# A change to a kernel

A Trainium2 kernel in raw Bass for eight cores. Each change is traced through the code before it is run; then its result is given, and at the end why.

## The inputs

From the reference program:

~~~python
D_MODEL = 1024
BATCH = 8
SEQ = 2048
DEPTH = 4
DEC_BATCH = 8
DEC_SEQ = 64
PAST_LEN = 1024
CHUNK = 64
D_MIX = D_MODEL
D_POOL = D_MIX // 2
D_CONV = D_MIX - D_POOL
POOL_WINDOWS = (2, 4, 8, 16)
N_POOL_GROUPS = len(POOL_WINDOWS)
POOL_GROUP = D_POOL // N_POOL_GROUPS
POOL_STATE = max(POOL_WINDOWS) - 1
N_CONV_HEADS = 8
CONV_HEAD = D_CONV // N_CONV_HEADS
CONV_WIDTH = 3
D_FF = ((8 * D_MODEL // 3 + 127) // 128) * 128
D_IN = D_POOL + 3 * D_CONV
EPS = 1e-6
kernel_name = "hybrid_pool_shortconv_streaming_encoder_step"
def setup_inputs(seed: int = 0) -> dict:
    key = jax.random.key(seed)
    ks = jax.random.split(key, 24)
    f32 = jnp.float32
    def nrm(k, shape, scale):
        return jax.random.normal(k, shape, f32) * scale
    def gain(k, shape):
        return 1.0 + 0.02 * jax.random.normal(k, shape, f32)
    return {
        "x_prompt": nrm(ks[0], (BATCH, SEQ, D_MODEL), 1.0),
        "x_sample": nrm(ks[1], (DEC_BATCH, DEC_SEQ, D_MODEL), 1.0),
        "state_pool": nrm(ks[2], (DEPTH, DEC_BATCH, POOL_STATE, D_POOL), 1.0),
        "state_conv": nrm(ks[3], (DEPTH, DEC_BATCH, CONV_WIDTH - 1, D_CONV), 1.0),
        "state_ffn_conv": nrm(ks[4], (DEPTH, DEC_BATCH, CONV_WIDTH - 1, 2 * D_FF), 1.0),
        "w_in": nrm(ks[5], (DEPTH, D_MODEL, D_IN), D_MODEL ** -0.5),
        "pool_mix": nrm(ks[6], (DEPTH, N_POOL_GROUPS, POOL_GROUP, POOL_GROUP), POOL_GROUP ** -0.5),
        "pool_scale": gain(ks[7], (DEPTH, D_POOL)),
        "conv_w": nrm(ks[8], (DEPTH, CONV_WIDTH, D_CONV), CONV_WIDTH ** -0.5),
        "g_pool_out": gain(ks[9], (DEPTH, D_POOL)),
        "g_conv_out": gain(ks[10], (DEPTH, D_CONV)),
        "w_out": nrm(ks[11], (DEPTH, D_MIX, D_MODEL), D_MIX ** -0.5),
        "g_pre_mix": gain(ks[12], (DEPTH, D_MODEL)),
        "g_post_mix": gain(ks[13], (DEPTH, D_MODEL)),
        "g_pre_ffn": gain(ks[14], (DEPTH, D_MODEL)),
        "g_post_ffn": gain(ks[15], (DEPTH, D_MODEL)),
        "w_up": nrm(ks[16], (DEPTH, D_MODEL, 2 * D_FF), D_MODEL ** -0.5),
        "ffn_conv_w": nrm(ks[17], (DEPTH, CONV_WIDTH, 2 * D_FF), CONV_WIDTH ** -0.5),
        "w_down": nrm(ks[18], (DEPTH, D_FF, D_MODEL), D_FF ** -0.5),
        "g_final": gain(ks[19], (D_MODEL,)),
    }
~~~

## The kernel

This version passes the check below. Parts that the changes do not touch are left out, as marked.

~~~python
import numpy as np
from contextlib import ExitStack
import concourse.bass as bass
import concourse.mybir as mybir
from concourse.bass_utils import run_bass_kernel_spmd
F32 = mybir.dt.float32
BF16 = mybir.dt.bfloat16
ALU = mybir.AluOpType
AF = mybir.ActivationFunctionType
PE, ACT, DVE, POOL, SP = "pe", "act", "dve", "pool", "sp"
COMPUTE = (PE, ACT, DVE, POOL)
ENGINES = (PE, ACT, DVE, POOL, SP)
NCORES = 8
L = 4
D = 1024
KT = 8
DFF = 2816
NPAIR = 22
SEQ = 2048
DSEQ = 64
EPS = 1e-6
UNIT = 2048
# ... lines 23 to 28 stand in the diff
PBANK = 512
H0 = 32
NB0 = 1152
PR1 = 896
S1 = 912
NB1 = 976
class Buf:
    def __init__(self, name, t, width, psum=False):
        self.name = name
        self.t = t
        self.width = width
        self.recs = []
        self.psum = psum
# ... lines 42 to 45 left out
        self.eng = eng
# ... lines 47 to 49 left out
        self.kind = kind
        self.cost = cost
        self.group = group
        self.after = after
# ... lines 54 to 61 left out
class Item:
    __slots__ = ("eng", "ops", "cost", "prio", "succ", "need", "ready", "kind", "idx")
    def __init__(self, eng, kind, prio):
        self.eng = eng
        self.ops = []
        self.cost = 0.0
        self.prio = prio
        self.succ = []
        self.need = 0
        self.ready = 0.0
        self.kind = kind
        self.idx = 0
# ... lines 74 to 79 stand in the diff
        self.group = None
        self.ngroup = 0
    def begin(self):
        self.ngroup += 1
        self.group = self.ngroup
    def end(self):
        self.group = None
    def op(self, eng, fn, reads=(), writes=(), dma=False, cost=0.1, kind=None, after=()):
        o = Op(eng, fn, dma, kind, cost, self.group, list(after), len(self.ops))
        deps = {}
        def span(b, lo, hi):
            assert 0 <= lo < hi <= b.width, (b.name, lo, hi, b.width)
            if b.psum:
                return lo // PBANK * PBANK, (hi + PBANK - 1) // PBANK * PBANK
            return lo, hi
        rd = [(b,) + span(b, lo, hi) for (b, lo, hi) in reads]
        wr = [(b,) + span(b, lo, hi) for (b, lo, hi) in writes]
        for (b, lo, hi) in rd:
            for (l2, h2, k2, o2) in b.recs:
                if l2 < hi and lo < h2 and (k2 == "w" or (b.psum and o2.eng != eng)):
                    deps[o2.seq] = o2
        for (b, lo, hi) in wr:
            for (l2, h2, k2, o2) in b.recs:
                if l2 < hi and lo < h2:
                    deps[o2.seq] = o2
        for (b, lo, hi) in wr:
            b.recs = [r for r in b.recs if not (lo <= r[0] and r[1] <= hi)]
            b.recs.append((lo, hi, "w", o))
        for (b, lo, hi) in rd:
            b.recs.append((lo, hi, "r", o))
        o.deps = list(deps.values())
        self.ops.append(o)
        return o
    def schedule(self):
        items, by_group, of = [], {}, {}
# ... lines 115 to 125 left out
        for it in items:
            pre = {}
            for o in it.ops:
                for d in o.deps:
                    pre[of[d.seq].idx] = True
                for d in o.after:
                    pre[of[d.seq].idx] = True
            pre.pop(it.idx, None)
            it.need = len(pre)
            for k in pre:
                items[k].succ.append(it)
# ... lines 137 to 143 stand in the diff
        cand = {}
# ... lines 145 to 152 stand in the diff
                    if it.kind == "w" and len(recent) >= 2:
                        s = max(s, recent[-2] - 1.5)
                    c = it.cost
                    if e == ACT and it.kind in ("silu", "root") and it.kind != table:
                        c += 1.4
                    if best is None or s + (0.02 if e == PE else 0.5 * c) < b_start:
                        best, b_start = it, s
                cand[e] = (best, b_start)
            stale = set()
            e = min((x for x in ENGINES if cand[x][0] is not None), key=lambda x: cand[x][1])
            it, s = cand[e]
            queue[e].remove(it)
            streams[e] += it.ops
            left -= 1
            stale.add(e)
            if it.ops[0].is_dma:
# ... lines 169 to 189 stand in the diff
                if e == ACT and it.kind in ("silu", "root"):
                    if it.kind != table:
                        c += 1.4
                    table = it.kind
                free[e] = s + c
                done = s + c
                lat = self.LAT[e]
# ... lines 197 to 203 stand in the diff
    def resolve(self):
        hist = {e: [] for e in (ACT, POOL, SP)}
        for e in ENGINES:
            for k, o in enumerate(self.streams[e]):
                o.pos = k
                if o.is_dma:
                    h = hist[e]
# ... lines 211 to 216 left out
        for e in ENGINES:
            for o in self.streams[e]:
                last = {}
                for d in o.deps:
                    if d.is_dma:
                        o.waits.append(d)
# ... lines 223 to 226 left out
                for d in last.values():
                    assert d.eng != e or d.pos < o.pos
                    d.signal = True
                    o.waits.append(d)
                if o.dma_prev is not None:
                    o.waits.append(o.dma_prev)
# ... lines 233 to 238 left out
    def emit(self, sems):
        tl = sems["tl"]
        dsem = sems["dma"]
        def run_stream(e, h):
            waited = {}
            for o in self.streams[e]:
                need = {}
                for d in o.waits:
                    if d.is_dma:
                        key = ("dma", d.eng, d.dma_sem)
                        val = d.dma_val
                        sem = dsem[d.eng][d.dma_sem]
                    else:
                        key = ("tl", d.eng)
                        val = d.count
                        sem = tl[d.eng]
# ... lines 255 to 263 left out
                if o.is_dma:
                    ins.then_inc(dsem[o.eng][o.dma_sem], 16)
                elif o.signal:
                    ins.then_inc(tl[o.eng], 1)
# ... lines 268 to 274 left out
class V:
    def __init__(self, b, off, n, dt, p=128):
        self.b = b
        self.off = off
        self.n = n
        self.dt = dt
        self.p = p
        if dt == F32:
            assert off + n <= b.width, (b.name, off, n, b.width)
            self.base = b.t[0:p, off:off + n]
        else:
            assert n % 2 == 0 and off + n // 2 <= b.width, (b.name, off, n, b.width)
            self.base = b.t[0:p, off:off + n // 2].bitcast(BF16)
    def ap(self, lo, hi):
        assert 0 <= lo < hi <= self.n, (self.b.name, lo, hi, self.n)
        return self.base[:, lo:hi]
    def r(self, lo, hi):
        assert 0 <= lo < hi <= self.n, (self.b.name, lo, hi, self.n)
        if self.dt == F32:
            return (self.b, self.off + lo, self.off + hi)
        return (self.b, self.off + lo // 2, self.off + (hi + 1) // 2)
    def rows(self, p):
        return self if p == self.p else V(self.b, self.off, self.n, self.dt, p)
def _fm(vec):
    return np.ascontiguousarray(vec.reshape(-1, 128).T)
def _unit(w, cols):
    k = w.shape[0] // 128
    u = w[:, cols].reshape(k, 128, len(cols)).transpose(1, 0, 2)
# ... lines 303 to 309 stand in the diff
    tab += [("d", i) for i in range(NPAIR // 2)]
    return tab
def pack_weights(w_in, w_out, w_up, w_down):
    tab = unit_table()
    out = np.empty((L, len(tab), 128, UNIT), np.float32)
    r = lambda base, j: np.arange(base + 128 * j, base + 128 * j + 128)
    for l in range(L):
        for q, (kind, i) in enumerate(tab):
# ... lines 318 to 339 left out
def build_nc():
    nc = bass.Bass("TRN2", target_bir_lowering=False)
    tab = unit_table()
    NU = len(tab)
    xp_d = nc.dram_tensor("xp", [SEQ, D], F32, kind="ExternalInput").ap()
    xs_d = nc.dram_tensor("xs", [DSEQ, D], F32, kind="ExternalInput").ap()
    stp_d = nc.dram_tensor("stp", [128, L * 4 * 15], F32, kind="ExternalInput").ap()
    stc_d = nc.dram_tensor("stc", [128, L * 4 * 2], F32, kind="ExternalInput").ap()
    stf_d = nc.dram_tensor("stf", [128, L * 44 * 4], F32, kind="ExternalInput").ap()
    vec_d = nc.dram_tensor("vecs", [128, NV], F32, kind="ExternalInput").ap()
    gain_d = nc.dram_tensor("gains", [L * 4 + 1, D], F32, kind="ExternalInput").ap()
    wts_d = nc.dram_tensor("wts", [L, NU, 128, UNIT], F32, kind="ExternalInput").ap()
    pm_d = nc.dram_tensor("pm", [L, 128, 512], F32, kind="ExternalInput").ap()
    yp_d = nc.dram_tensor("yp", [SEQ, D], F32, kind="ExternalOutput").ap()
    ys_d = nc.dram_tensor("ys", [DSEQ, D], F32, kind="ExternalOutput").ap()
# ... lines 355 to 357 left out
    G_PREM, G_POSTM, G_PREF, G_POSTF, G_FIN = 0, 1, 2, 3, 4 * L
    HW = H0 + NB0
    es = ExitStack()
    with es:
        def sbuf(name, n32):
            t = es.enter_context(nc.sbuf_tensor("sb_" + name, [128, n32], F32))
            return Buf(name, t, n32)
# ... lines 365 to 367 left out
        b_g = sbuf("g", 2 * D)
        b_pm = sbuf("pm", 256)
        b_vec = sbuf("vec", NV)
        b_stp = sbuf("stp", L * 4 * 15)
        b_stc = sbuf("stc", L * 4 * 2)
        b_cv = sbuf("cv", L * 4 * 15)
        b_cc = sbuf("cc", L * 4 * 2)
# ... lines 375 to 380 stand in the diff
        R_N = 4 * NB0 + NPAIR * NB0 // 2
        b_r = sbuf("r", R_N)
        pst = es.enter_context(nc.psum_tensor("psum_all", [128, 8 * PBANK], F32))
        b_ps = Buf("ps", pst, 8 * PBANK, psum=True)
        sems = {"tl": {e: es.enter_context(nc.semaphore("tl_" + e)) for e in COMPUTE},
                "dma": {e: [es.enter_context(nc.semaphore("d_%s_%d" % (e, i))) for i in range(8)]
                        for e in (ACT, POOL, SP)}}
        P = Prog()
        xv = [V(b_x, i * D, D, F32) for i in range(9)]
        hv = [V(b_h, kt * HW // 2, HW, BF16) for kt in range(KT)]
        h3 = b_h.t[:, :].bitcast(BF16).rearrange("p (k c) -> p k c", k=KT)
        wslot = [V(b_w, s * UNIT // 2, UNIT, BF16) for s in range(NSLOT)]
        gv = {"post": V(b_g, 0, D, F32), "pre": V(b_g, D, D, F32), "tmp": V(b_tp, D, D, F32)}
        vec = V(b_vec, 0, NV, F32)
# ... lines 395 to 401 stand in the diff
        tmp = [V(b_tp, i * D, D, F32) for i in range(2)]
        junk = [V(b_tp, i * D, D, BF16) for i in range(2)]
        hst = [V(b_hs, i * 512, D, BF16) for i in range(2)]
        o = 0
        def take(n, cnt, dt=F32):
            nonlocal o
            w = n if dt == F32 else n // 2
            vs = [V(b_r, o + i * w, n, dt) for i in range(cnt)]
# ... lines 410 to 424 left out
        cat = [V(b_r, cat_off + kt * NB0 // 2, NB0, BF16) for kt in range(KT)]
        o = 0
        fa = take(NB0, 4)
        actv = take(NB0, NPAIR, BF16)
        assert o <= R_N, o
        def vcol(l, off):
            c = l * NV_L + off
# ... lines 432 to 445 stand in the diff
        def act_op(out_ap, out_rs, in_ap, in_rs, func, n, psum, scale=None, bias=None, accum=None, kind=None):
            kw = {}
            reads, writes = list(in_rs), list(out_rs)
            if scale is not None:
                if isinstance(scale, tuple):
                    kw["scale"] = scale[0]
                    reads.append(scale[1])
                else:
                    kw["scale"] = scale
            if bias is not None:
                kw["bias"] = bias[0]
                reads.append(bias[1])
            if accum is not None:
                kw["accum_out"] = accum[0]
                writes.append(accum[1])
            after = ()
            if kind is not None:
                after = order["root" if kind == "silu" else "silu"][-1:]
            ob = P.op(ACT, lambda h: h.activation(out=out_ap, in_=in_ap, func=func, **kw), reads=reads, writes=writes,
                      cost=t_act(n, psum, bias is not None or isinstance(scale, tuple)) + (0.19 if accum else 0.0),
                      kind=kind, after=after)
            if kind is not None:
                order[kind].append(ob)
        def act(out, in_, func, **kw):
            (ov, olo, ohi), (iv, ilo, ihi) = out, in_
            act_op(ov.ap(olo, ohi), [ov.r(olo, ohi)], iv.ap(ilo, ihi), [iv.r(ilo, ihi)], func, ihi - ilo, iv.b.psum, **kw)
        def tt(eng, out, in0, in1, op):
            (ov, olo, ohi), (av, alo, ahi), (bv, blo, bhi) = out, in0, in1
            oa, aa, ba = ov.ap(olo, ohi), av.ap(alo, ahi), bv.ap(blo, bhi)
            P.op(eng, lambda h: h.tensor_tensor(oa, aa, ba, op),
                 reads=[av.r(alo, ahi), bv.r(blo, bhi)], writes=[ov.r(olo, ohi)],
                 cost=t_dve(ohi - olo) if eng == DVE else t_pool(ohi - olo))
        def stt_op(oa, ors, aa, ars, scalar, ba, brs, op0, op1, n):
            reads = list(ars) + list(brs)
            if isinstance(scalar, tuple):
                sc = scalar[0]
                reads.append(scalar[1])
# ... lines 483 to 489 stand in the diff
                   bv.ap(blo, bhi), [bv.r(blo, bhi)], op0, op1, ohi - olo)
        def ts(out, in0, scalar, op):
            (ov, olo, ohi), (av, alo, ahi) = out, in0
            oa, aa = ov.ap(olo, ohi), av.ap(alo, ahi)
            sc, sr = scalar
            P.op(DVE, lambda h: h.tensor_scalar(oa, aa, sc, None, op), reads=[av.r(alo, ahi), sr],
                 writes=[ov.r(olo, ohi)], cost=0.12 + 0.0006 * (ohi - olo))
        def copy(eng, out_ap, out_r, in_ap, in_r):
            if eng == ACT:
                act_op(out_ap, [out_r], in_ap, [in_r], AF.Copy, 4, True)
            else:
                P.op(eng, lambda h: h.tensor_copy(out_ap, in_ap), reads=[in_r], writes=[out_r],
                     cost=0.3 if eng == POOL else 0.09)
        def vcopy(eng, out, in_):
            (ov, olo, ohi), (iv, ilo, ihi) = out, in_
            copy(eng, ov.ap(olo, ohi), ov.r(olo, ohi), iv.ap(ilo, ihi), iv.r(ilo, ihi))
        def memset(eng, out, val):
# ... lines 507 to 515 stand in the diff
                ring[0] += 1
            s = ring[0]
            ring[0] += n
            return [(s + i) % 8 for i in range(n)]
        memset(DVE, (ones128, 0, 128), 1.0 / 128)
        memset(DVE, (onesblk, 0, 128), 0.0)
        oa = onesblk.base[0:64, 0:64]
        P.op(DVE, lambda h: h.memset(oa, 1.0 / 64), writes=[onesblk.r(0, 128)])
        ob = onesblk.base[64:128, 64:128]
        P.op(DVE, lambda h: h.memset(ob, 1.0 / 64), writes=[onesblk.r(0, 128)])
        memset(DVE, (epsv, 0, 1), EPS)
        for g in range(4):
            w = 2 << g
# ... lines 529 to 541 stand in the diff
                done_upto = min(wstate["live"]) if wstate["live"] else wstate["used"]
                if q - NSLOT >= done_upto or (limit is not None and limit <= 0):
# ... lines 544 to 550 stand in the diff
        def next_unit(kind):
            q = wstate["used"]
            wstate["used"] += 1
            (_, ui) = wseq[q]
            assert tab[ui][0] == kind, (tab[ui], kind)
            wstate["live"].add(q)
            if wstate["issued"] <= q:
                issue_weights()
            assert wstate["issued"] > q
            return wslot[q % NSLOT], q
        def release(q):
            wstate["live"].discard(q)
            issue_weights()
        ss_ctr = [0]
        def ss_col(p):
            c = ss_ctr[0] % 32
# ... lines 567 to 606 stand in the diff
        def tiles_of(bi):
            ts_ = []
# ... lines 609 to 658 stand in the diff
                def z_mm(c, bank, j, ui, half):
                    ws = zu[j][ui][0]
                    a, n = H0 + c["a"], c["n"]
                    P.begin()
                    for kt in range(KT):
                        mm((bank, 0, n), (ws, kt * 256 + half * 128, kt * 256 + half * 128 + 128),
                           (hv[kt], a, a + n), kt == 0, kt == KT - 1)
# ... lines 666 to 668 left out
                def z_part(j, ci, i):
                    c = chunks[ci]
                    a, n = c["a"], c["n"]
                    lastc = ci == len(chunks) - 1
                    samp = bi == 1 and lastc
                    o15, o2 = (l * 4 + j) * 15, (l * 4 + j) * 2
                    v, cu = vb[j], cub[j]
# ... lines 676 to 695 left out
                    cur, off = v, 16
                    w = 2 << j
                    for k in range(j + 1):
                        sh = 1 << k
                        if k == j:
                            tt(POOL, (tf, 0, n), (cur, off, off + n), (cur, off - sh, off - sh + n), ALU.add)
                        else:
                            ext = w - 2 * sh
                            dst = Tk[k]
                            tt(POOL, (dst, 16 - ext, 16 + n), (cur, off - ext, off + n),
                               (cur, off - ext - sh, off + n - sh), ALU.add)
# ... lines 707 to 712 stand in the diff
                    bu = zbank(0)
                    z_mm(c, bu, j, 1, 0)
                    tt(DVE, (cu, 2, 2 + n), (bu, 0, n), (gc, 0, n), ALU.mult)
# ... lines 716 to 729 stand in the diff
                        e = 2 + (n if bi == 0 else PR1 - a)
                        copy(POOL, b_cc.t[:, o2:o2 + 2], (b_cc, o2, o2 + 2), cu.ap(e - 2, e), cu.r(e - 2, e))
                        if samp:
                            e = 16 + n
                            copy(POOL, b_stp.t[:, o15:o15 + 15], (b_stp, o15, o15 + 15), v.ap(e - 15, e),
                                 v.r(e - 15, e))
# ... lines 736 to 776 stand in the diff
                            a, p = t["a"], t["p"]
                            P.begin()
                            for kt in (2 * ui, 2 * ui + 1):
                                for hf in range(2):
                                    c0_ = (kt % 2) * D + hf * 512
                                    mm((banks[2 * pk + hf], 0, 512), (lhs[kt], a, a + p), (ws, c0_, c0_ + 512),
                                       kt == 0, kt == nk - 1)
                            P.end()
# ... lines 785 to 795 stand in the diff
                    P.op(DVE, lambda h, o_=hc_ap, i_=hs_ap: h.tensor_copy(o_, i_),
                         reads=[hv[kt].r(H0 + NB0 - 2, H0 + NB0) for kt in range(KT)],
                         writes=[(b_hc, l * KT, l * KT + KT)])
                else:
                    hc_ap = b_hc.t[:, l * KT:l * KT + KT].bitcast(BF16).rearrange("p (k c) -> p k c", c=2)
                    hd_ap = h3[:, :, H0 - 2:H0]
                    P.op(DVE, lambda h, o_=hd_ap, i_=hc_ap: h.tensor_copy(o_, i_),
# ... lines 803 to 809 stand in the diff
                    for kt in range(KT):
                        mm((bank, lo, lo + n), (ws, kt * 256 + t_ * 128, kt * 256 + t_ * 128 + 128),
                           (hv[kt], H0 + a, H0 + a + n), kt == 0, kt == KT - 1)
                    P.end()
                def conv(dst, pieces, jt, state, tail):
                    if state is not None:
# ... lines 816 to 867 left out
                def u_full(i, ws):
                    fs = []
                    for t_ in range(2):
# ... lines 871 to 885 left out
                            conv(f, pieces, jt, None, None)
                        else:
                            ks = take_banks(2, True)
                            base = ks[0] * PBANK
                            u_mm(ws, t_, banks[ks[0]], 0, -2, 512)
                            u_mm(ws, t_, banks[ks[1]], 0, 510, NB1 - 510)
# ... lines 892 to 905 stand in the diff
                if last_layer and bi == 1:
                    dma(SP, offn_d, b_uo.t[:, :], reads=[(b_uo, 0, b_uo.width)])
                    for (bp_, bs_, dd) in ((b_cv, b_stp, opool_d), (b_cc, b_stc, oconv_d)):
                        for s, bb in enumerate((bp_, bs_)):
                            dma(SP, dd[s], bb.t[:, :], reads=[(bb, 0, bb.width)])
                boundary = last_layer and bi == 0
                if boundary:
                    load_gain("tmp", G_PREM)
                du = [next_unit("d") for _ in range(NPAIR // 2)]
                waiting = []
                groups = [[t] for t in tiles[:-NLAST]] + [tiles[-NLAST:]]
# ... lines 917 to 934 stand in the diff
        P.resolve()
        run = P.emit(sems)
        with nc.Block() as block:
            @block.sync
            def _(h):
                run(SP, h)
            @block.scalar
            def _(h):
                run(ACT, h)
            @block.vector
            def _(h):
                run(DVE, h)
            @block.gpsimd
            def _(h):
                run(POOL, h)
            @block.tensor
            def _(h):
# ... lines 952 to 991 left out
        of = np.asarray(r["offn"]).reshape(128, L, 44, 2, 2)
# ... lines 993 to 997 left out
~~~

## The check

Each version is built for the chip and then run in the instruction-level simulator with its race detector on. The run must end, and the outputs must be finite and agree with the reference within bounds. A version can fail by a data race, a semaphore race, a deadlock, NaN or inf, wrong values, a read of memory that it has not written, or a refusal by the build. The simulator fills memory that was never written with NaN and refuses most reads of bytes that still belong to an earlier tile. The race detector takes semaphore waits and drains, with what follows from them, as order. Queue order serves between TensorE's matmuls and transposes, except in the row-tile case below; on another engine it does not order a compute instruction's write after an earlier compute instruction's read, whatever the distance. It also counts as data races, when nothing orders them, two engines on one PSUM bank and 32-partition quadrant, reads included; two matmuls from different row tiles of one tiling mode into one bank and quadrant; and two Pool instructions in which different Q7 cores both read or both write the same 16 partitions, the cores being counted from each operand's start partition. A wait on an engine's compute instruction covers its earlier compute instructions. Most reads of SBUF or PSUM bytes last written under another tensor's name are refused, padding included.

## Change 1, to the kernel above

~~~diff
--- before.py
+++ after.py
@@ -23,6 +23,7 @@
 NSLOT = 14
 NLEAD = 3
 NLAST = 2
+ZORDER = (3, 2, 1, 0)
 V_PSCALE, V_GPOOL, V_GCONV, V_CW, V_FW = 0, 4, 8, 12, 24
 NV_L = 156
 NV = L * NV_L
@@ -74,6 +75,7 @@
 class Prog:
     DMA_RING = 8
     LOOK = {PE: 24, ACT: 48, DVE: 48, POOL: 40, SP: 24}
+    PE_SLACK = 1.0
     LAT = {PE: 0.25, ACT: 0.12, DVE: 0.10, POOL: 0.12, SP: 0.0}
     def __init__(self):
         self.ops = []
@@ -137,7 +139,7 @@
         queue = {e: [it for it in items if it.eng == e] for e in ENGINES}
         free = {e: 0.0 for e in ENGINES}
         table = "none"
-        link = {"w": 0.0, "t": 0.0, "d": 0.0}
+        link = 0.0
         streams = {e: [] for e in ENGINES}
         recent = []
         left = len(items)
@@ -145,8 +147,12 @@
         stale = set(ENGINES)
         while left:
             for e in stale:
-                best, b_start = None, 0.0
+                best, b_start, held = None, 0.0, False
                 for it in queue[e][:self.LOOK[e]]:
+                    if it.kind == "f":
+                        if held:
+                            continue
+                        held = True
                     if it.need:
                         continue
                     s = max(free[e], it.ready)
@@ -169,21 +175,16 @@
                 free[e] = s + (0.62 if e == POOL else 0.15)
                 k = it.kind
                 if k == "w":
-                    b = max(s + 1.6, link["w"])
-                    link["w"] = b + 3.2
-                    done = b + 4.2
+                    link = max(s + 1.6, link) + 3.1
+                    done = link + 1.3
                     recent.append(done)
                     stale.add(POOL)
                 elif k == "t":
-                    b = max(s + 1.0, link["t"])
-                    dur = 2.6 if link["w"] > b else 1.5
-                    link["t"] = b + dur
-                    done = b + dur + 0.9
+                    link = max(s + 0.8, link) + 1.5
+                    done = link + 0.8
                 else:
-                    b = max(s + 1.4, link["d"])
-                    dur = it.cost * (1.7 if link["w"] > b else 1.0)
-                    link["d"] = b + dur
-                    done = b + dur + 1.2
+                    link = max(s + 1.4, link) + it.cost
+                    done = link + 1.2
                 lat = 0.08
             else:
                 c = it.cost + (0.0 if e == PE else 0.04)
@@ -197,7 +198,8 @@
             for t in it.succ:
                 t.need -= 1
                 own = t.eng == e and not it.ops[0].is_dma
-                t.ready = max(t.ready, done + ((0.0 if e == PE else 0.06) if own else lat))
+                slack = self.PE_SLACK if t.eng == PE and t.kind == "mix" and not own else 0.0
+                t.ready = max(t.ready, done + slack + ((0.0 if e == PE else 0.06) if own else lat))
                 if t.need == 0:
                     stale.add(t.eng)
         self.streams = streams
@@ -303,7 +305,7 @@
     return u.reshape(128, k * len(cols))
 def unit_table():
     tab = []
-    for j in range(4):
+    for j in ZORDER:
         tab += [("z", 2 * j), ("z", 2 * j + 1)]
     tab += [("o", i) for i in range(4)]
     tab += [("u", i) for i in range(NPAIR)]
@@ -375,6 +377,7 @@
         b_uo = sbuf("uo", L * 44 * 4)
         b_hc = sbuf("hc", L * KT)
         b_cst = sbuf("cst", 128 + 1 + 64 + 3)
+        b_id = sbuf("id", 64)
         b_ss = sbuf("ss", 32)
         b_tp = sbuf("tp", 2 * D)
         b_hs = sbuf("hs", 2 * 512)
@@ -395,7 +398,9 @@
         pmbuf = V(b_pm, 0, 512, BF16)
         ones128 = V(b_cst, 0, 128, BF16)
         onesblk = V(b_cst, 64, 128, BF16)
+        ident = V(b_id, 0, 128, BF16)
         epsv = V(b_cst, 128, 1, F32)
+        halfv = V(b_cst, 193, 1, F32)
         invc = [V(b_cst, 129 + 16 * g, 16, F32) for g in range(4)]
         banks = [V(b_ps, k * PBANK, PBANK, F32) for k in range(8)]
         bankpair = [V(b_ps, k * 2 * PBANK, 2 * PBANK, F32) for k in range(4)]
@@ -432,14 +437,15 @@
             return vec.ap(c, c + 1), vec.r(c, c + 1)
         def t_act(n, psum, ptr):
             return (0.165 if psum else 0.205) + 0.00084 * n + (0.1 if ptr else 0.0)
-        def t_dve(n):
-            return 0.08 + 0.05 * (n > 64) + 0.00113 * n
+        def t_dve(n, near=False):
+            return 0.15 if n <= 64 else (0.17 + 0.00163 * n if near else 0.17 + 0.00109 * n)
         def t_pool(n):
             return 0.2 if n <= 32 else 0.1 + 0.0023 * n
+        mixing = [False]
         def mm(out, lhsT, rhs, start, stop):
             (ov, olo, ohi), (lv, llo, lhi), (rv, rlo, rhi) = out, lhsT, rhs
             oa, la, ra = ov.rows(lhi - llo).ap(olo, ohi), lv.ap(llo, lhi), rv.ap(rlo, rhi)
-            P.op(PE, lambda h: h.matmul(oa, la, ra, start=start, stop=stop),
+            P.op(PE, lambda h: h.matmul(oa, la, ra, start=start, stop=stop), kind="mix" if mixing[0] else None,
                  reads=[lv.r(llo, lhi), rv.r(rlo, rhi)], writes=[ov.r(olo, ohi)],
                  cost=max(0.07, ((ohi - olo) / 2.4 + 2.5) / 1000))
         order = {"silu": [], "root": []}
@@ -483,7 +489,7 @@
             else:
                 sc = scalar
             P.op(DVE, lambda h: h.scalar_tensor_tensor(oa, aa, sc, ba, op0, op1), reads=reads, writes=list(ors),
-                 cost=t_dve(n))
+                 cost=t_dve(n, n <= 512 and not ars[0][0].psum))
         def stt(out, in0, scalar, in1, op0, op1):
             (ov, olo, ohi), (av, alo, ahi), (bv, blo, bhi) = out, in0, in1
             stt_op(ov.ap(olo, ohi), [ov.r(olo, ohi)], av.ap(alo, ahi), [av.r(alo, ahi)], scalar,
@@ -507,9 +513,9 @@
             (ov, olo, ohi) = out
             oa = ov.ap(olo, ohi)
             P.op(eng, lambda h: h.memset(oa, val), writes=[ov.r(olo, ohi)], cost=0.12)
-        def dma(eng, out_ap, in_ap, reads=(), writes=(), cost=2.0, kind="d"):
+        def dma(eng, out_ap, in_ap, reads=(), writes=(), cost=2.0, kind="d", after=()):
             P.op(eng, lambda h: h.dma_start(out=out_ap, in_=in_ap), reads=list(reads), writes=list(writes), dma=True,
-                 cost=cost, kind=kind)
+                 cost=cost, kind=kind, after=after)
         ring = [0]
         def take_banks(n, even=False):
             if even and ring[0] % 2:
@@ -529,13 +535,20 @@
             memset(DVE, (invc[g], 0, 16), 1.0)
             for t in range(min(w - 1, 16)):
                 memset(DVE, (invc[g], t, t + 1), float(w) / (t + 1))
+        memset(DVE, (ident, 0, 128), 1.0)
+        ida = ident.ap(0, 128)
+        P.op(POOL, lambda h: h.affine_select(ida, ida, [[1, 128]], ALU.is_equal, 0.0, base=0, channel_multiplier=-1),
+             reads=[ident.r(0, 128)], writes=[ident.r(0, 128)], cost=0.6)
         hz = h3[:, :, H0 - 2:H0]
         P.op(DVE, lambda h: h.memset(hz, 0.0), writes=[hv[kt].r(H0 - 2, H0) for kt in range(KT)])
-        def load_gain(slot, row):
+        def load_gain(slot, row, kind="d"):
             g = gv[slot]
-            dma(SP, g.ap(0, D), gain_d[row:row + 1, :].broadcast_to([128, D]), writes=[g.r(0, D)], cost=2.0)
+            dma(SP, g.ap(0, D), gain_d[row:row + 1, :].broadcast_to([128, D]), writes=[g.r(0, D)], cost=1.8,
+                kind=kind, after=turned)
         wseq = [(l, ui) for blk in range(2) for l in range(L) for ui in range(NU)]
         wstate = {"issued": 0, "used": 0, "live": set()}
+        turned = []
+        wgate = {}
         def issue_weights(limit=None):
             while wstate["issued"] < len(wseq):
                 q = wstate["issued"]
@@ -544,7 +557,7 @@
                     break
                 (l, ui) = wseq[q]
                 sv = wslot[q % NSLOT]
-                dma(POOL, sv.ap(0, UNIT), wts_d[l, ui], writes=[sv.r(0, UNIT)], kind="w")
+                dma(POOL, sv.ap(0, UNIT), wts_d[l, ui], reads=wgate.pop(q, ()), writes=[sv.r(0, UNIT)], kind="w" if q >= NSLOT else "f", cost=3.1, after=turned)
                 wstate["issued"] += 1
                 if limit is not None:
                     limit -= 1
@@ -567,40 +580,68 @@
             ss_ctr[0] += 1
             v = V(b_ss, c, 1, F32, p)
             return v.ap(0, 1), v.r(0, 1), v
-        def rstd_tok(src, p, jk):
+        def rstd_tok(src, p, used, eng=ACT):
             a1, r1, v1 = ss_col(p)
-            act((jk.rows(p), 0, D), src, AF.Square, accum=(a1, r1))
+            (sv, slo, shi) = src
+            if isinstance(used, V):
+                oj, rj, sj = used.rows(p).ap(0, D), [used.r(0, D)], sv.ap(slo, shi)
+            else:
+                (vs, lo) = used
+                w0, st = vs[0].off, vs[1].off - vs[0].off
+                oj = vs[0].b.t[0:p, w0:w0 + 8 * st].bitcast(BF16).rearrange("p (k c) -> p k c", k=8)[:, :, lo:lo + 128]
+                rj = [v.r(lo, lo + 128) for v in vs[:8]]
+                sj = sv.ap(slo, shi).rearrange("p (k c) -> p k c", k=8)
+            act_op(oj, rj, sj, [sv.r(slo, shi)], AF.Square, D, sv.b.psum, scale=1.0 / 32, accum=(a1, r1))
             a2, r2, v2 = ss_col(p)
+            if eng == POOL:
+                P.op(POOL, lambda h: h.tensor_scalar(a2, a1, EPS, -0.5, ALU.add, ALU.pow), reads=[r1], writes=[r2],
+                     cost=0.35)
+                return (a2, r2)
             ev = epsv.rows(p)
-            act((v2, 0, 1), (v1, 0, 1), AF.Ln, scale=1.0 / D, bias=(ev.ap(0, 1), ev.r(0, 1)), kind="root")
+            act((v2, 0, 1), (v1, 0, 1), AF.Ln, bias=(ev.ap(0, 1), ev.r(0, 1)), kind="root")
             act((v2, 0, 1), (v2, 0, 1), AF.Exp, scale=-0.5, kind="root")
             return (a2, r2)
         hst_ctr = [0]
-        def pre_tile(t, gslot):
+        def pre_tile(t, gslot, used, eng=ACT, pair=None):
             p = t["p"]
             x = xv[t["x"]].rows(p)
-            rs = rstd_tok((x, 0, D), p, junk[t["k"]])
-            hb = hst[hst_ctr[0] % 2].rows(p)
+            k = hst_ctr[0] % 2
             hst_ctr[0] += 1
+            hb = hst[k].rows(p)
+            rs = rstd_tok((x, 0, D), p, used, eng)
             stt((hb, 0, D), (x, 0, D), rs, (gv[gslot].rows(p), 0, D), ALU.mult, ALU.mult)
             a = H0 + t["a"]
-            src, dst = hb.ap(0, D), h3[:, :, a:a + p]
-            P.op(SP, lambda h: h.dma_start_transpose(out=dst, in_=src), reads=[hb.r(0, D)],
-                 writes=[hv[kt].r(a, a + p) for kt in range(KT)], dma=True, kind="t")
-        def final_tile(t, gslot, dst):
+            dst, wr = h3[:, :, a:a + p], [hv[kt].r(a, a + p) for kt in range(KT)]
+            if pair is not None:
+                mixing[0] = True
+                P.begin()
+                for kt in range(KT):
+                    mm((pair[kt // 4], kt % 4 * 128, kt % 4 * 128 + p), (hb, kt * 128, kt * 128 + 128), (ident.rows(p), 0, p),
+                       True, True)
+                P.end()
+                mixing[0] = False
+                o = pair[0].off
+                src = pst[:, o:o + 2 * PBANK].rearrange("p (k c) -> p k c", k=KT)[:, :, 0:p]
+                act_op(dst, wr, src, [(b_ps, o, o + 2 * PBANK)], AF.Copy, KT * p, True)
+                return
+            src = hb.ap(0, D)
+            turned.append(P.op(SP, lambda h: h.dma_start_transpose(out=dst, in_=src), reads=[hb.r(0, D)],
+                               writes=wr, dma=True, kind="t"))
+            del turned[:-1]
+        def final_tile(t, gslot, dst, used):
             p = t["p"]
             x = xv[t["x"]].rows(p)
-            rs = rstd_tok((x, 0, D), p, junk[t["k"]])
+            rs = rstd_tok((x, 0, D), p, used)
             stt((x, 0, D), (x, 0, D), rs, (gv[gslot].rows(p), 0, D), ALU.mult, ALU.mult)
             dma(SP, dst, x.ap(0, D), reads=[x.r(0, D)], cost=1.5)
         tmp_ctr = [0]
-        def post_tile(t, pk, add_eng, ntmp=2):
+        def post_tile(t, pk, used, add_eng, ntmp=2):
             p = t["p"]
             f = bankpair[pk].rows(p)
-            t["k"] = tmp_ctr[0] % ntmp
+            k = tmp_ctr[0] % ntmp
             tmp_ctr[0] += 1
-            rs = rstd_tok((f, 0, D), p, junk[t["k"]])
-            tv = tmp[t["k"]].rows(p)
+            rs = rstd_tok((f, 0, D), p, used)
+            tv = tmp[k].rows(p)
             stt((tv, 0, D), (f, 0, D), rs, (gv["post"].rows(p), 0, D), ALU.mult, ALU.mult)
             x = xv[t["x"]].rows(p)
             tt(add_eng, (x, 0, D), (x, 0, D), (tv, 0, D), ALU.add)
@@ -609,50 +650,60 @@
             n, t0 = (NB0, 0) if bi == 0 else (PR1, NB0)
             for i in range(n // 128):
                 a = t0 + 128 * i
-                ts_.append(dict(x=i, a=128 * i, p=128, k=i % 2, src=xp_d[a:a + 128, :], dst=yp_d[a:a + 128, :]))
+                ts_.append(dict(x=i, a=128 * i, p=128, src=xp_d[a:a + 128, :], dst=yp_d[a:a + 128, :]))
             if bi == 1:
-                ts_.append(dict(x=7, a=S1, p=64, k=0, src=xs_d[:, :], dst=ys_d[:, :]))
+                ts_.append(dict(x=7, a=S1, p=64, src=xs_d[:, :], dst=ys_d[:, :]))
             return ts_
-        def load_x(t):
+        def load_x(t, gate=(), kind="f"):
             x = xv[t["x"]].rows(t["p"])
-            dma(SP, x.ap(0, D), t["src"], writes=[x.r(0, D)], cost=1.6)
+            dma(SP, x.ap(0, D), t["src"], reads=gate, writes=[x.r(0, D)], cost=1.6, kind=kind)
         btiles = [tiles_of(0), tiles_of(1)]
-        load_x(btiles[0][0])
-        load_gain("pre", G_PREM)
+        first = btiles[0]
+        def xr(i):
+            return xv[i].r(0, 1)
+        def sr(i):
+            return wslot[i].r(0, 2)
+        load_x(first[0])
+        load_gain("pre", G_PREM, "f")
+        load_x(first[1])
+        load_x(first[2])
+        wgate.update({0: (xr(first[1]["x"]),), 4: (xr(first[4]["x"]),), 6: (xr(first[7]["x"]),)})
         issue_weights(2)
-        for t in btiles[0][1:3]:
+        dma(POOL, pmbuf.ap(0, 512), pm_d[0], writes=[pmbuf.r(0, 512)], cost=0.8, kind="f")
+        issue_weights(2)
+        dma(SP, vec.ap(0, NV), vec_d, writes=[vec.r(0, NV)], cost=1.0, kind="f")
+        load_x(first[3], (sr(2),))
+        for t in first[4:6]:
             load_x(t)
-        dma(POOL, pmbuf.ap(0, 512), pm_d[0], writes=[pmbuf.r(0, 512)], cost=0.8)
-        dma(SP, vec.ap(0, NV), vec_d, writes=[vec.r(0, NV)], cost=1.0)
+        issue_weights(2)
+        load_x(first[6], (sr(4),))
+        for t in first[7:]:
+            load_x(t)
+        for bb, dd in ((b_stp, stp_d), (b_stc, stc_d), (b_uo, stf_d)):
+            dma(SP, bb.t[:, :], dd, writes=[(bb, 0, bb.width)], cost=1.0, kind="f")
         v3 = b_vec.t[:, :].rearrange("p (l c) -> p l c", l=L)
         sg, sp_ = v3[:, :, V_GPOOL:V_GPOOL + 4], v3[:, :, V_PSCALE:V_PSCALE + 4]
-        for t in btiles[0][:3]:
-            pre_tile(t, "pre")
+        for i, t in enumerate(first[:3]):
+            pre_tile(t, "pre", junk[i % 2], ACT, [banks[2 * i], banks[2 * i + 1]])
         P.op(DVE, lambda h: h.tensor_tensor(sg, sg, sp_, ALU.mult), reads=[vec.r(0, NV)], writes=[vec.r(0, NV)])
-        late_pre = []
-        def first_loads():
-            issue_weights()
-            for t in btiles[0][3:]:
-                load_x(t)
-            for bb, dd in ((b_stp, stp_d), (b_stc, stc_d), (b_uo, stf_d)):
-                dma(SP, bb.t[:, :], dd, writes=[(bb, 0, bb.width)], cost=1.0)
-        late_pre += [(t, "pre") for t in btiles[0][3:]]
+        late_pre = [(t, "pre", True) for t in first[3:]]
         CH = [[dict(a=0, n=384), dict(a=384, n=384), dict(a=768, n=384)],
               [dict(a=0, n=512), dict(a=512, n=464)]]
-        started = False
         for bi in range(2):
             tiles = btiles[bi]
             chunks = CH[bi]
             nb = NB0 if bi == 0 else NB1
             for l in range(L):
                 last_layer = l == L - 1
-                zu = [[next_unit("z"), next_unit("z")] for j in range(4)]
+                zu = {j: [next_unit("z"), next_unit("z")] for j in ZORDER}
+                ou = [next_unit("o") for _ in range(4)]
                 if ring[0] % 2:
                     ring[0] += 1
                 zr = [(ring[0] + i) % 8 for i in range(8)]
                 zc = [0, 0, 0]
-                def zbank(kind, zr=zr, zc=zc):
-                    base, n = ((0, 4), (4, 2), (6, 2))[kind]
+                zlay = [((0, 4), (4, 2), (6, 2))]
+                def zbank(kind, zr=zr, zc=zc, zlay=zlay):
+                    base, n = zlay[0][kind]
                     k = zr[base + zc[kind] % n]
                     zc[kind] += 1
                     return banks[k]
@@ -707,6 +758,7 @@
                             cur, off = dst, 16
                     if bi == 0 and ci == 0:
                         tt(POOL, (tf, 0, 16), (tf, 0, 16), (invc[j], 0, 16), ALU.mult)
+                    stt((po, 0, n), (tf, 0, n), 1.0 / w, (v, 16, 16 + n), ALU.mult, ALU.subtract)
                     bg = zbank(0)
                     z_mm(c, bg, j, 0, 1)
                     act((gc, 0, n), (bg, 0, n), AF.Copy)
@@ -716,14 +768,13 @@
                     if samp:
                         q = 2 + S1 - 2 - a
                         copy(DVE, cu.ap(q, q + 2), cu.r(q, q + 2), b_stc.t[:, o2:o2 + 2], (b_stc, o2, o2 + 2))
-                    ts((cav, 0, n), (cu, 2, 2 + n), vcol(l, V_CW + 8 + j), ALU.mult)
+                    act((cav, 0, n), (cu, 2, 2 + n), AF.Copy, scale=vcol(l, V_CW + 8 + j))
                     bb = zbank(0)
                     z_mm(c, bb, j, 1, 1)
                     for k, sh in ((1, 1), (0, 2)):
                         stt((cav, 0, n), (cu, 2 - sh, 2 - sh + n), vcol(l, V_CW + 4 * k + j), (cav, 0, n),
                             ALU.mult, ALU.add)
                     tt(DVE, (cav, 0, n), (bb, 0, n), (cav, 0, n), ALU.mult)
-                    stt((po, 0, n), (tf, 0, n), 1.0 / w, (v, 16, 16 + n), ALU.mult, ALU.subtract)
                     if lastc:
                         e = 16 + (n if bi == 0 else PR1 - a)
                         copy(POOL, b_cv.t[:, o15:o15 + 15], (b_cv, o15, o15 + 15), v.ap(e - 15, e), v.r(e - 15, e))
@@ -736,41 +787,27 @@
                             e = 2 + n
                             copy(POOL, b_stc.t[:, o2:o2 + 2], (b_stc, o2, o2 + 2), cu.ap(e - 2, e), cu.r(e - 2, e))
                     bp = zbank(1)
+                    mixing[0] = True
                     mm((bp, 0, n), (pmbuf, j * 128, j * 128 + 128), (po, 0, n), True, True)
+                    mixing[0] = False
                     act((sp, 0, n), (bp, 0, n), AF.Square, scale=vcol(l, V_PSCALE + j))
                     act((sc, 0, n), (cav, 0, n), AF.Square)
                     b1 = zbank(2)
+                    mixing[0] = True
                     mm((b1, 0, n), (onesblk, 0, 128), (sc, 0, n), True, True)
+                    mixing[0] = False
                     act((rc, 0, n), (b1, 0, n), AF.Ln, bias=eps_b(), kind="root")
                     act((rc, 0, n), (rc, 0, n), AF.Exp, scale=-0.5, kind="root")
                     stt((cat[4 + j], a, a + n), (cav, 0, n), vcol(l, V_GCONV + j), (rc, 0, n), ALU.mult, ALU.mult)
                     b2 = zbank(2)
+                    mixing[0] = True
                     mm((b2, 0, n), (ones128, 0, 128), (sp, 0, n), True, True)
+                    mixing[0] = False
                     act((rp, 0, n), (b2, 0, n), AF.Ln, bias=eps_b(), kind="root")
                     act((rp, 0, n), (rp, 0, n), AF.Exp, scale=-0.5, kind="root")
                     stt((cat[j], a, a + n), (bp, 0, n), vcol(l, V_GPOOL + j), (rp, 0, n), ALU.mult, ALU.mult)
-                i = 0
-                for ci in range(len(chunks)):
-                    for j in range(4):
-                        z_part(j, ci, i)
-                        i += 1
-                        if not started:
-                            started = True
-                            first_loads()
-                        for _ in range(2):
-                            if late_pre:
-                                t, gs = late_pre.pop(0)
-                                pre_tile(t, gs)
-                        if ci == len(chunks) - 1:
-                            for (_, q) in zu[j]:
-                                release(q)
-                    if ci == 0:
-                        assert not late_pre
-                        load_gain("post", 4 * l + G_POSTM)
-                        load_gain("pre", 4 * l + G_PREF)
-                ring[0] = zr[0]
-                def tile_mm(ts_, lhs, nk, units, relq=None):
-                    pks = [take_banks(2, True)[0] // 2 for _ in ts_]
+                def tile_mm(ts_, lhs, nk, units, relq=None, pk=None):
+                    pks = [pk if pk is not None else take_banks(2, True)[0] // 2 for _ in ts_]
                     for ui in range(nk // 2):
                         ws, q = units[ui]
                         for t, pk in zip(ts_, pks):
@@ -785,11 +822,37 @@
                         if relq:
                             release(q)
                     return pks
-                ou = [next_unit("o") for _ in range(4)]
-                for ti, t in enumerate(tiles):
-                    pk, = tile_mm([t], cat, KT, ou, ti == len(tiles) - 1)
-                    post_tile(t, pk, POOL)
-                    pre_tile(t, "pre")
+                todo = list(tiles)
+                def out_tile(pk=None):
+                    t = todo.pop(0)
+                    pk, = tile_mm([t], cat, KT, ou, pk=pk)
+                    post_tile(t, pk, (cat, t["a"]), DVE if len(todo) < 2 else POOL)
+                    pre_tile(t, "pre", (cat, t["a"]), POOL)
+                i = 0
+                for ci in range(len(chunks)):
+                    lastc = ci == len(chunks) - 1
+                    if lastc:
+                        zlay[0] = ((0, 4), (4, 1), (5, 1))
+                    for j in ZORDER:
+                        z_part(j, ci, i)
+                        i += 1
+                        for _ in range(2):
+                            if late_pre:
+                                t, gs, te = late_pre.pop(0)
+                                pre_tile(t, gs, junk[len(late_pre) % 2], ACT, [zbank(0), zbank(0)] if te else None)
+                        if lastc:
+                            for (_, q) in zu[j]:
+                                release(q)
+                            out_tile(zr[6] // 2)
+                    if ci == 0:
+                        assert not late_pre
+                        load_gain("post", 4 * l + G_POSTM, "d" if bi or l else "f")
+                        load_gain("pre", 4 * l + G_PREF)
+                ring[0] = zr[0]
+                while todo:
+                    out_tile()
+                for (_, q) in ou:
+                    release(q)
                 if bi == 0:
                     hc_ap = b_hc.t[:, l * KT:l * KT + KT].bitcast(BF16).rearrange("p (k c) -> p k c", c=2)
                     hs_ap = h3[:, :, H0 + NB0 - 2:H0 + NB0]
@@ -803,7 +866,7 @@
                          reads=[(b_hc, l * KT, l * KT + KT)],
                          writes=[hv[kt].r(H0 - 2, H0) for kt in range(KT)])
                 if l + 1 < L or bi == 0:
-                    dma(POOL, pmbuf.ap(0, 512), pm_d[(l + 1) % L], writes=[pmbuf.r(0, 512)], cost=0.8)
+                    dma(POOL, pmbuf.ap(0, 512), pm_d[(l + 1) % L], writes=[pmbuf.r(0, 512)], cost=0.8, after=turned)
                 load_gain("post", 4 * l + G_POSTF)
                 def u_mm(ws, t_, bank, lo, a, n):
                     P.begin()
@@ -892,14 +955,15 @@
                             conv(f, [(0, 1, NB1, base)], jt, base + S1, base + PR1 - 78)
                         fs.append(f)
                     gate(i, fs[0], fs[1], 0, nb)
-                lead = [next_unit("u") for _ in range(NLEAD)]
+                nlead = NLEAD + bi
+                lead = [next_unit("u") for _ in range(nlead)]
                 for ci in range(len(ubound)):
-                    for i in range(NLEAD):
+                    for i in range(nlead):
                         u_lead(i, lead[i][0], ci)
                         if ci == len(ubound) - 1:
                             release(lead[i][1])
                 load_gain("pre", (4 * (l + 1) + G_PREM) if not last_layer else G_FIN)
-                for i in range(NLEAD, NPAIR):
+                for i in range(nlead, NPAIR):
                     ws, wq = next_unit("u")
                     u_full(i, ws)
                     release(wq)
@@ -917,18 +981,18 @@
                 for gi, grp in enumerate(groups):
                     pks = tile_mm(grp, actv, NPAIR, du, gi == len(groups) - 1)
                     for t, pk in zip(grp, pks):
-                        post_tile(t, pk, DVE, ntmp=1 if boundary else 2)
+                        post_tile(t, pk, (actv, t["a"]), DVE, ntmp=1 if boundary else 2)
                         if not last_layer:
-                            pre_tile(t, "pre")
+                            pre_tile(t, "pre", (actv, t["a"]))
                             continue
-                        final_tile(t, "pre", t["dst"])
+                        final_tile(t, "pre", t["dst"], (actv, t["a"]))
                         if boundary and t["x"] < len(btiles[1]):
-                            load_x(btiles[1][t["x"]])
-                            waiting.append((dict(btiles[1][t["x"]], k=0), "tmp"))
+                            load_x(btiles[1][t["x"]], kind="d")
+                            waiting.append((btiles[1][t["x"]], "tmp"))
                             if len(waiting) > 2:
-                                pre_tile(*waiting.pop(0))
+                                pre_tile(*waiting.pop(0), junk[0])
                 if boundary:
-                    late_pre += waiting
+                    late_pre += [(t, gs, False) for (t, gs) in waiting]
                     hz1 = h3[:, :, H0 + PR1:H0 + S1]
         assert wstate["used"] == len(wseq), (wstate, len(wseq))
         P.schedule()
~~~

### Trace

Step 1. Hunks in order.
- Constants: ZORDER (3,2,1,0) and PE_SLACK.
- Scheduler: a `held` rule for kind "f", one `link` scalar, and a slack for "mix" items. These set stream order only.
- `unit_table`: z units listed in ZORDER.
- Buffers: b_id (64 words), `ident`, `halfv` at b_cst word 193.
- Cost functions, kind on `mm`, and `after` on `dma`.
- Setup: identity by memset and `affine_select`; `load_gain` and weight DMAs get `after=turned`; `wgate` adds reads.
- `rstd_tok`, `pre_tile`, `final_tile`, `post_tile`: scratch now passed as `used`; optional PE transpose into a bank pair; optional Pool pow.
- Start loads: gated order. `late_pre` holds triples.
- Layer: `ou` taken early, `zlay`, stt for `po` moved up, cav scaled on ACT, out tiles interleaved with the last chunk.
- nlead = NLEAD + bi. Down phase: scratch in actv. Boundary: `junk[0]`, then `late_pre += [(t, gs, False) ...]`.

Step 2. Can the `held` rule stall the scheduler? The item of lowest index over all engines heads its queue and all its predecessors are earlier, so its `need` is 0. If it is "f", it is the first "f" seen. Progress is always possible. The `after` lists point to ops already created, so they add no cycle.

Step 3. Weights. `zu = {j: [...] for j in ZORDER}` consumes units 0,1 for j=3, 2,3 for j=2, and so on, which matches `for j in ZORDER: tab += [("z", 2*j), ("z", 2*j+1)]`; `pack_weights` uses the same table. Twelve units (8 z, 4 o) are live with NSLOT 14. At the start six are issued by the three calls of two. The request for q=6 calls `issue_weights()` with min(live)=0 and goes on through q=13. Slots suffice. With nlead 4 in block 1 there are 4 live u units, also within 14.

Step 4. Gates. wgate 0 reads x tile 1, loaded before; wgate 4 reads x tile 4, loaded before the third `issue_weights(2)`; load 3 reads slot 2, already written by q2; load 6 reads slot 4; wgate 6 reads x tile 7, loaded before q6 is issued. Each read has a writer earlier in program order.

Step 5. Identity. DVE writes 1.0 over 128 bf16 columns, then Pool keeps column minus partition equal to 0. Both name ident.r(0,128), so the write is followed by a tracked wait. `halfv` is within 196 words and is never read in the printed lines.

Step 6. PE transpose. The three first tiles take banks 0-1, 2-3, 4-5. Each of 8 matmuls writes 128 columns: kt 0..3 in the first bank, 4..7 in the second. All have start True, and nothing accumulates across them, so clearing written-bits harms nothing. The copy reads `pst[:, o:o+1024]` as (8,128). For the late tiles the pair is two calls of `zbank(0)`. The printed part shows bg, bu and bb, and a fourth draw lies in omitted lines. With four draws per part and two per tile the pair starts at an even position and is adjacent; the omitted draw is not visible, so this stays unproved but plausible.

Step 7. Interleaved out tiles. Last chunk: block 0 has a=768, block 1 has a=512. The four `out_tile(zr[6] // 2)` calls cover tokens 0..511. Cat columns 0..511 are written in earlier chunks for every j. The pre_tile then rewrites h columns 0..511, while `z_mm` reads from H0+768 or H0+512 up. Banks: zlay becomes 4+1+1, leaving zr[6], zr[7] free, an even pair since ring was made even. PSUM dependencies are tracked by bank in `span`. This closes.

Step 8. Scratch in cat or actv. The Square writes columns lo..lo+128 of the first eight views, after that tile's own matmuls read them; for the last group both tiles have finished their matmuls and each has its own columns. The strided view spans 8*576 words and `rj` names each piece. For p=64 the columns are 912..1039, inside NB0=1152, and no other tile of block 1 uses them. No fault.

Step 9. Scratch in b_tp. `tmp` and `junk` are V(b_tp, i*D, ...), and `gv["tmp"]` is V(b_tp, D, D, F32), words 1024..2047. So junk[1], words 1024..1535, lies on the first half of the "tmp" gain. Who uses junk[1] while that gain is live? In block 0's start the gain slot is "pre", so `junk[i % 2]` and `junk[len(late_pre) % 2]` are harmless. At the boundary `load_gain("tmp", G_PREM)` fills words 1024..2047, `ntmp=1` holds post_tile to tmp[0], and `pre_tile(*waiting.pop(0), junk[0])` avoids it. The old code forced the same with `dict(..., k=0)`.

Step 10. The rest of the boundary queue. Tiles x=0..7 are appended; after x=2 the length is 3 and tile 0 is popped; by x=7 tile 5 is popped; x=8 appends nothing. Tiles 6 and 7 remain and go to `late_pre` with "tmp". In block 1, layer 0, after the first `z_part`:
`t, gs, te = late_pre.pop(0)` leaves length 1, then `junk[len(late_pre) % 2]` is junk[1].
`rstd_tok` writes (x/32)^2 as 1024 bf16 values into words 1024..1535 of b_tp. The next op, `stt((hb,0,D),(x,0,D),rs,(gv[gslot]...,0,D))`, reads words 1024..2047 as the gain. Columns 0..511 now hold pairs of bf16 squares read as fp32, about 1e-3 instead of about 1. Tile 7 pops to length 0, uses junk[0], but reads the same ruined gain.

Step 11. Is the gain reloaded in between? The only `load_gain("tmp", ...)` stands under `if boundary:`, earlier in program order. No line restores it. Is it a race instead? Square writes junk[1].r and the stt reads gv["tmp"].r, both on Buf b_tp with overlapping words, so a dependency is recorded and waited for. The bytes are written, finite and under the same tensor name; the result is simply wrong. Tokens 1920..2047 of the prompt and all 64 sample tokens enter layer 0 with half their features near zero, which no later norm undoes.

Step 12. Remaining items. The moved `po` stt reads tf after its Pool correction and v, both earlier. The Pool `tensor_scalar` with pow has SBUF operands only, which suits an engine without PSUM access; the Trainium skill does not say whether pow is taken there. The ACT Copy with a column scale is SBUF to SBUF, within the scale operand that "ScalarE: Activation LUTs" describes as a per-partition pointer.

Step 13. Weighing. The fault of step 10 is met on every schedule, since overlaps follow program order. The unproved points (fourth bank draw, Pool pow) are only possible. The forecast is finite outputs that miss the reference in the last prompt tile and the sample.

Verdict before the run: it gives wrong values (chance of passing: 5 in 100).

### Result

The version was refused by the build.

~~~text
AssertionError: tensor_scalar on nc.gpsimd: op0=add and op1=pow must each be one of bypass, add, subtract, mult, max, min, is_equal, is_gt, is_ge, is_le, is_lt, the Pool engine's TENSOR_SCALAR op set (neuron-cc: NCC_IXCG966 "Instruction engine check failed (Pool)"; a bit-vector op pair is a Vector-engine-only form there, NCC_IBIR766). not_equal and the bit-vector ops run on nc.vector.tensor_scalar; divide, pow, mod and abs_max on neither engine's tensor_scalar
  line 1011, in build_nc: @block.gpsimd
  line 1013, in _: run(POOL, h)
  line 265, in run_stream: ins = o.fn(h)
  line 597, in <lambda>: P.op(POOL, lambda h: h.tensor_scalar(a2, a1, EPS, -0.5, ALU.add, ALU.pow), reads=[r1], writes=[r2],
~~~

## Trying a fix

The message rejects op1=pow on nc.gpsimd's tensor_scalar and says that neither engine's tensor_scalar takes it. Line 597 is the new `if eng == POOL` branch of `rstd_tok`, reached through `pre_tile(..., POOL)` in `out_tile`; lines 265, 1013 and 1011 only issue the Pool stream. Step 12 left pow open. It is the only printed pow. The repair has to supply (a1 + EPS)^-0.5 with accepted instructions. Moving pow to DVE would be refused too. The `Ln` and `Exp` below the branch compute it on ACT, where `post_tile` already uses them in the same phase. A second fault stands behind the refusal: by steps 9 to 11, `junk[1]` overwrites `gv["tmp"]` in the boundary's `late_pre` tiles. Those entries carry te False, so they must use `junk[0]`, as the boundary loop does.

~~~diff
--- before.py
+++ after.py
@@ -594,8 +594,4 @@
             act_op(oj, rj, sj, [sv.r(slo, shi)], AF.Square, D, sv.b.psum, scale=1.0 / 32, accum=(a1, r1))
             a2, r2, v2 = ss_col(p)
-            if eng == POOL:
-                P.op(POOL, lambda h: h.tensor_scalar(a2, a1, EPS, -0.5, ALU.add, ALU.pow), reads=[r1], writes=[r2],
-                     cost=0.35)
-                return (a2, r2)
             ev = epsv.rows(p)
             act((v2, 0, 1), (v1, 0, 1), AF.Ln, bias=(ev.ap(0, 1), ev.r(0, 1)), kind="root")
@@ -828,5 +824,5 @@
                     pk, = tile_mm([t], cat, KT, ou, pk=pk)
                     post_tile(t, pk, (cat, t["a"]), DVE if len(todo) < 2 else POOL)
-                    pre_tile(t, "pre", (cat, t["a"]), POOL)
+                    pre_tile(t, "pre", (cat, t["a"]))
                 i = 0
                 for ci in range(len(chunks)):
@@ -840,5 +836,5 @@
                             if late_pre:
                                 t, gs, te = late_pre.pop(0)
-                                pre_tile(t, gs, junk[len(late_pre) % 2], ACT, [zbank(0), zbank(0)] if te else None)
+                                pre_tile(t, gs, junk[len(late_pre) % 2 if te else 0], ACT, [zbank(0), zbank(0)] if te else None)
                         if lastc:
                             for (_, q) in zu[j]:
~~~

No printed pow remains, and the mean from the scaled Square feeds the same Ln and Exp as every other tile. The two late boundary tiles now leave words 1024..2047 of b_tp whole. Buffer sizes, banks and semaphores stay as they are; more root items on ACT only alter the tracked schedule. The refusal came before the PE stream was built, so a fault there could still show, and the fourth bank draw rests on left-out lines. A pass is the likelier outcome. Chance of passing: 80 in 100.

The patched version passed the check.

The pass confirms that the build takes the `Ln` and `Exp` root for these tiles; the patched version was not run on a chip. The patch cures the refusal and gives up the Pool root of `out_tile`, leaving `eng` without effect in `rstd_tok`. The `junk[0]` choice was not tested alone, so the gain fault stays unproven by a run.

## Why change 1 failed

Whether an instruction is legal depends on the engine, the form and the ALU operation together, not only on where its operands lie; the build's message is the source of that rule here. `P.op` stores the call unexamined, so the operation is first tested when the stream is emitted. Before the change `rstd_tok` had no Pool branch, and its root went through ACT for each tile.

On a chip. The build refuses this version, so no program exists and nothing reaches a chip.

The trace in hindsight. Step 12 reached the right instruction but weighed it only by its SBUF operands and left pow open. Operand memory does not make an operation legal. Step 13 then ranked "Pool pow" as merely possible, below a numeric fault, though a refused build comes before any output. The printed code gave a warning: `ts` issues `tensor_scalar` only on DVE, the printed Pool arithmetic before the change goes through `tt`, and the old root used `AF.Ln` and `AF.Exp`. The new line was the only printed `tensor_scalar` on Pool.

Steps 9 to 11 hold on recount: tiles 6 and 7 are left, and tile 6 takes `junk[1]`, words 1024 to 1535, over the live "tmp" gain. Wrong values would likely follow, but no run had that fault without the refusal in front of it. The patched version lacks it: late tiles with `te` False take `junk[0]`.

To carry over. When a change puts an ALU operation into an instruction form and engine that the kernel has not used for it, such as pow in a Pool `tensor_scalar`, check the operation against that form's allowed set as well as the operand memories. Rank an unresolved legality question ahead of numeric faults, because the build meets it first.
